# A change to a kernel

A Trainium2 kernel in raw Bass. Each change is traced through the code before it is run; then its result is given, and at the end why.

## The inputs

From the reference program:

~~~python
D_MODEL = 1024
BATCH = 1
SEQ = 512
DEPTH = 1
N_META = 16
BLOCK_Q = 128
EPS = 1e-6
NEG_INF = -1e30
SSM_WIDTH = D_MODEL // 2
SSM_GROUP = 16
SSM_GROUPS = SSM_WIDTH // SSM_GROUP
SSM_STATE = 64
DT_MIN = 1e-3
DT_MAX = 1e-1
ATT_HEADS = 4
QK_DIM = 64
V_DIM = 2 * QK_DIM
ATT_WIDTH = ATT_HEADS * V_DIM
QK_COLS = ATT_HEADS * 2 * QK_DIM
IN_COLS = SSM_WIDTH + 2 * QK_COLS + ATT_WIDTH + 2 * D_MODEL
SPLITS = (SSM_WIDTH,
          SSM_WIDTH + QK_COLS,
          SSM_WIDTH + 2 * QK_COLS,
          SSM_WIDTH + 2 * QK_COLS + ATT_WIDTH,
          SSM_WIDTH + 2 * QK_COLS + ATT_WIDTH + D_MODEL)
D_FF = ((8 * D_MODEL // 3 + 127) // 128) * 128
CONV_W = 3
DEPTH_2 = 2
CHUNK = 64
D_MIX = D_MODEL
GROUP_W = D_MIX // 4
NORM_EPS = 1e-6
MASK_VALUE = -1e30
GATE_FLOOR = 1e-20
A_KERNEL = 31
B_HEADS = 4
B_DK = GROUP_W // B_HEADS
B_DV = GROUP_W // B_HEADS
C_HEADS = 4
C_HEADDIM = GROUP_W // C_HEADS
C_GROUPS = 2
C_STATE = 128
C_CONV = 4
D_HEADS = 4
D_Q_RANK = 256
def setup_inputs(seed=0):
    out = dict(first_inputs(seed))
    for name, value in second_inputs(seed + 1).items():
        if name != "x":
            out[name + "_2"] = value
    return out
def setup_inputs(seed=0):
    import zlib
    import numpy as np
    out = dict(_drawn_inputs(seed))
    spreads = {}
    factors = {'ssm_a_re': 8.0,
     'ssm_a_im': 2.803,
     'ssm_log_dt': 2.808,
     'ssm_b_re': 3.942,
     'ssm_b_im': 3.935,
     'ssm_c_re': 3.981,
     'ssm_c_im': 3.941,
     'ssm_glu_b': 8.0,
     'q_norm_g': 4.218,
     'k_norm_g': 4.335,
     'subln_g': 3.981,
     'conv_b': 6.959,
     'post_norm_g_2': 3.042,
     'a_dw_b_2': 4.817,
     'a_ln_g_2': 8.0,
     'a_ln_b_2': 8.0,
     'a_pw_b_2': 5.95,
     'b_norm_g_2': 6.365,
     'c_norm_g_2': 3.848,
     'd_qa_g_2': 8.0,
     'd_kva_g_2': 8.0}
    for name, (base, spread) in spreads.items():
        noise = np.random.default_rng([zlib.crc32(name.encode()), seed]).standard_normal(out[name].shape)
        drawn = base * np.exp(spread * noise) if base else spread * noise
        out[name] = jnp.asarray(drawn.astype(out[name].dtype))
    for name, factor in factors.items():
        out[name] = (out[name] * factor).astype(out[name].dtype)
    return out
~~~

## The kernel

This version passes the check below. Parts that the changes do not touch are left out, as marked.

~~~python
from contextlib import ExitStack
import numpy as np
import concourse.bass as bass
from concourse import mybir
F32 = mybir.dt.float32
I32 = mybir.dt.int32
ACT = mybir.ActivationFunctionType
ALU = mybir.AluOpType
AX = mybir.AxisListType
P = 128
D = 1024
KD = D // P
NMETA = 16
SEQ = 512
T = SEQ + NMETA
H = T // 2
# ... lines 17 to 21 left out
HEADS = 4
# ... lines 23 to 28 left out
NB4 = T // 4
S5A, S5B = 11, 12
QKR = 96
VEC1 = [("g1", 8), ("qg", 1), ("kg", 1), ("d", 4), ("glub", 4), ("g2", 8), ("cw0", NFF), ("cw1", NFF), ("cw2", NFF),
# ... lines 33 to 39 stand in the diff
    for name, n in table:
        out[name] = (at, at + n)
        at += n
# ... lines 43 to 45 left out
CC, NCC = columns(CONSTS)
# ... lines 47 to 54 left out
NSW = 2048
SWQ, SWR, SWK, SWV, SWP = 0, 768, 1024, 1280, 1536
# ... lines 57 to 59 left out
    def __call__(self, name, add=1):
# ... lines 61 to 64 left out
def build(nc, a, out):
    with ExitStack() as ctx:
        def sb(name, shape, dt=F32):
            return ctx.enter_context(nc.sbuf_tensor(name, shape, dt))
        SEMS = {}
# ... lines 70 to 72 left out
        PS = [ctx.enter_context(nc.psum_tensor(f"PS{p}", [P, 2, 512], F32)) for p in range(4)]
        for b in range(8):
            sem(f"ba{b}")
# ... lines 76 to 87 left out
        for name in ("par_in", "cst_in", "sc_far", "g_full", "ones_in", "eps_ready", "v_zero", "v_ready", "s5_dt", "ys_gelu",
                     "out_done", "dve_step", "act_step", "pool_step", "sq_ready", "rms_root", "hn_ready", "s5_x", "s5_ph",
                     "s5_ph_free", "s5_s", "s5_s_free", "s5_y", "trig_arg", "trig", "s5_in", "bb_raw", "bb", "cc", "s5_bt", "dk",
                     "toep_z", "toep_k", "toep", "x_again", "qk_sq", "qk_root", "qk_n", "sc_ready", "ex_ready", "w_comb", "wt_ready",
# ... lines 92 to 99 stand in the diff
        HN = sb("HN", [P, KD, T])
        R = sb("R", [P, T])
        PJ = sb("PJ", [P, NPROJ, T])
        V = sb("V", [P, 5, 512])
# ... lines 104 to 106 left out
        def c(name, lo=0, n=None, rows=P):
            s, e = CC[name]
            return cst[0:rows, s + lo:e if n is None else s + lo + n]
# ... lines 110 to 174 left out
        PJ2 = PJ[:].rearrange("p a b -> p (a b)")[:, 0:NPROJ * SEQ].rearrange("p (a b) -> p a b", a=NPROJ)
        HNf = HN[:].rearrange("p a b -> p (a b)")
        XK = X[:, :, NMETA:T]
        SW = V[:].rearrange("p a b -> p (a b)")[:, 0:NSW]
# ... lines 179 to 215 left out
        KRR = R[:, 0:SEQ]
# ... lines 217 to 229 left out
        CQ = PJ2[:, 18:20, :]
        WD = PJ2[:, 17:19, :].rearrange("p a b -> p (a b)").rearrange("p (a b c) -> p a b c", a=2, b=4)
        BT = PJ2[:, 17:19, :].rearrange("p a b -> p (a b)").rearrange("p (t c) -> p t c", t=4)
        QR = PJ2[:, 20:24, :]
        KF = PJ2[:, 24:28, :]
        rr = slice(64, QKR)
        def bank(b):
            return PS[b // 2][:, b % 2, :]
        def ps(p):
            return PS[p][:].rearrange("p a b -> p (a b)")
        def halves(p, rows=P):
# ... lines 241 to 276 left out
        def _(pe):
# ... lines 278 to 283 left out
                if counted:
                    n.base[f"free{p}"] = n.base.get(f"free{p}", 0) + 1
            def slot(k):
# ... lines 287 to 300 stand in the diff
                s, value = n.now("hn_ready")
                pe.wait_ge(s, value - (KD - 1 - b))
            pe.wait_ge(SEMS["ones_in"], 16)
            norm_sum()
            def proj(k, p, first=False):
                slot(k % 4)
                put(p)
                for h in range(2):
                    for b in range(KD):
                        if first and h == 0:
                            chunk_in(b)
                        ins = mm(PS[p][:, h, 0:H], ring[:, k % 4, b * P:b * P + P], HN[:, b, h * H:h * H + H],
# ... lines 313 to 349 left out
                    ins = nc.tensor.transpose(ps(p)[:, x * P:x * P + P], BB[:, g // 2, 8 * (g % 2) + x, :], c("ident"))
# ... lines 351 to 435 left out
                    ins = nc.tensor.transpose(o, WC[0:rows, t % 2, k0:k0 + P], c("ident", 0, rows, rows))
# ... lines 437 to 487 left out
                    ins = nc.tensor.transpose(ps(h)[:, t * P:t * P + rows], OR[0:rows, h * 5 + t, :], c("ident", 0, rows, rows))
# ... lines 489 to 503 left out
            for i in range(2):
                for k in range(WSLOTS):
                    s = (2 + k) % 4
                    slot(s)
                    for x in range(2):
                        p = 2 * (k % 2) + x
                        put(p)
                        for h in range(2):
                            for b in range(4):
                                src = PJ[:, (8 + b) if x == 0 else (4 + b), h * H:h * H + H]
                                ins = mm(PS[p][:, h, 0:H], ring[:, s, (4 * x + b) * P:(4 * x + b) * P + P], src,
# ... lines 515 to 519 left out
            for i in range(2):
                for k in range(WSLOTS):
# ... lines 522 to 524 left out
                    for h in range(2):
                        for b in range(KD):
                            ins = mm(PS[k][:, h, 0:H], ring[:, s, b * P:b * P + P], PJ[:, 12 + b, h * H:h * H + H],
                                     start=(b == 0), stop=(b == KD - 1))
# ... lines 529 to 535 stand in the diff
                    slot(s)
                    put(k)
                    for h in range(2 if k % 2 == 0 else 1):
                        for b in range(KD):
                            dst = PS[k][:, h, 0:257] if k % 2 == 0 else PS[k][:, 0, :]
                            src = HN[:, b, 14 + 257 * h:271 + 257 * h] if k % 2 == 0 else HN[:, b, NMETA:T]
# ... lines 542 to 567 left out
            def take(b):
                s, uses = n.now(f"bf{b}")
                if uses:
                    pe.wait_ge(s, uses)
                n(f"bf{b}")
            turned = [0]
            for l in range(LAYERS):
                take(0)
                for k in range(KD):
                    pe.wait_ge(*n("sq_ready"))
# ... lines 578 to 580 left out
                def part(j, lo=0, hi=KD):
# ... lines 582 to 585 left out
                    for i in range(lo, hi):
                        if j == 0:
                            chunk_in(i)
                        ins = mm(bank(b), ring[:, r, i * P:i * P + P], HN[:, i, 0:SEQ], start=(i == 0), stop=(i == KD - 1))
                        if i == 0:
                            freed(ins, (r - 1) % WSLOTS)
                    if hi == KD:
                        ins.then_inc(SEMS[f"ba{b}"], 1)
                def half(i):
                    part(10 + i // 2, 4 * (i % 2), 4 * (i % 2) + 4)
                def d_sums():
                    pe.wait_ge(*n("d_tok"))
                    take(2)
                    for b in range(2):
                        ins = mm(bank(2), c("ones"), SQD[:, b, :], start=(b == 0), stop=(b == 1))
                    ins.then_inc(SEMS["ba2"], 1)
# ... lines 602 to 618 stand in the diff
                        take(b)
                        mm(bank(b)[0:64], SW[:, hk:hk + 64], CK, start=True, stop=True).then_inc(SEMS[f"ba{b}"], 1)
                def d_values():
                    for x in range(2):
                        take(2 + x)
                        for t in (2 * x, 2 * x + 1):
                            ins = mm(bank(2 + x)[:, (t % 2) * 256:(t % 2) * 256 + 256], CK[:, t * P:t * P + P], SW[:, SWV:SWV + 256],
                                     start=True, stop=True)
                        ins.then_inc(SEMS[f"ba{2 + x}"], 1)
                def d_score(h, t):
                    b = 2 + t % 2
                    take(b)
                    mm(bank(b)[:, 0:t * P + P], QF[0:QKR, h, t * P:t * P + P], KF[0:QKR, h, 0:t * P + P],
                       start=True, stop=True).then_inc(SEMS[f"bd{b}"], 1)
                def d_turn(t):
# ... lines 634 to 638 left out
                        ins = nc.tensor.transpose(bank(4)[:, b * P:b * P + P], SD[:, t, b * P:b * P + P], c("ident"))
                    ins.then_inc(SEMS["d_tr"], 1)
# ... lines 641 to 646 left out
                def d_out():
                    pe.wait_ge(*n("d_mul"))
# ... lines 649 to 651 left out
                            ins = nc.tensor.transpose(bank(2 + cc)[:, t * P:t * P + P], OD[:, t, cc * P:cc * P + P], c("ident"))
                        ins.then_inc(SEMS[f"bd{2 + cc}"], 1)
                def b_diag():
                    pe.wait_ge(*n("b_mul"))
                    for cc in range(2):
                        take(6 + cc)
                        mm(bank(6 + cc), c("pair64"), MB[:, cc, :], start=True, stop=True).then_inc(SEMS[f"bd{6 + cc}"], 1)
                def b_level(i):
# ... lines 660 to 662 left out
                    for x in range(8):
                        cc, t = x // 4, x % 4
                        for hh in range(2):
# ... lines 666 to 669 left out
                            if x == 7:
                                ins.then_inc(SEMS[f"bd{6 + hh}" if i < 4 else f"ba{6 + hh}"], 1)
                def b_values():
                    pe.wait_ge(*n("b_tok"))
                    for x in range(2):
# ... lines 675 to 677 left out
                            ins = nc.tensor.transpose(bank(6 + x)[:, y * P:y * P + P], PJ2[:, 4 + cc, t * P:t * P + P], c("ident"))
                        ins.then_inc(SEMS[f"ba{6 + x}"], 1)
                def b_keys():
                    pe.wait_ge(*n("b_mul"))
                    for x in range(2):
# ... lines 683 to 685 left out
                            ins = nc.tensor.transpose(bank(6 + x)[:, y * P:y * P + P], BK[:, cc, t * P:t * P + P], c("ident"))
                        ins.then_inc(SEMS[f"ba{6 + x}"], 1)
# ... lines 688 to 711 left out
                def b_sums():
                    pe.wait_ge(*n("b_tok"))
                    for cc in range(2):
                        take(4 + cc)
                        mm(bank(4 + cc), c("pair64"), SQB[:, cc, :], start=True, stop=True).then_inc(SEMS[f"ba{4 + cc}"], 1)
# ... lines 717 to 736 left out
                def c_decay():
                    pe.wait_ge(*n("c_mul"))
                    for h in range(4):
                        take(2 + h)
                        mm(bank(2 + h), c("sel4", h * P, P, 4), AC4[0:4, :], start=True, stop=True).then_inc(SEMS[f"ba{2 + h}"], 1)
# ... lines 742 to 753 left out
                            ins = nc.tensor.transpose(bank(b0 + x)[:, y * P:y * P + P], PJ2[:, src + cc, t * P:t * P + P], c("ident"))
# ... lines 755 to 762 left out
                def c_states():
                    pe.wait_ge(*n("c_mul"))
                    pe.wait_ge(*n("c_tok"))
# ... lines 766 to 772 left out
                def c_out():
                    pe.wait_ge(*n("c_mul", 2))
# ... lines 775 to 786 left out
                def c_sums():
                    pe.wait_ge(*n("c_tok"))
                    for g in range(2):
                        take(4 + g)
                        mm(bank(4 + g), c("ones"), SQC[:, g, :], start=True, stop=True).then_inc(SEMS[f"ba{4 + g}"], 1)
                part(0)
                part(1)
                part(2)
                part(3)
# ... lines 796 to 805 stand in the diff
                d_query(2)
                d_query(3)
                part(7)
# ... lines 809 to 813 left out
                pe.wait_ge(*n("d_tok"))
# ... lines 815 to 894 left out
                take(2)
                for i in range(KD):
                    j = NPROJ + i
                    slot(j % WSLOTS)
                    take(j % 2)
                    for x, src in enumerate((24, 25, 26, 27, 20, 21, 22, 23)):
                        if i == 0 and x % 2 == 0:
                            pe.wait_ge(*n("y_done"))
                        b = src - 20
                        ins = mm(bank(j % 2), ring[:, j % WSLOTS, b * P:b * P + P], PJ2[:, src, :], start=(x == 0), stop=(x == KD - 1))
# ... lines 905 to 914 stand in the diff
            n = Tally("act", act, SEMS)
            af = nc.scalar.activation
# ... lines 917 to 919 left out
            def mark(name):
                act.drain().then_inc(SEMS[name], 1)
# ... lines 922 to 924 left out
            def norm(src, ready, nb=2, width=H):
                log_exp()
                for k in range(KD):
                    ready(k)
                    af(HN[:, k, 0:nb * width], src[:, k, :], ACT.Square).then_inc(SEMS["sq_ready"], 1)
                root(nb, width)
            def root(nb=2, width=H):
# ... lines 932 to 934 left out
                af(R[:, 0:nb * width], R[:, 0:nb * width], ACT.Exp, scale=-0.5).then_inc(SEMS["rms_root"], 1)
# ... lines 936 to 938 left out
            for k in range(KD):
                act.wait_ge(SEMS[f"x_in{k}"], 16)
                af(HN[:, k, :], X[:, k, :], ACT.Square).then_inc(SEMS["sq_ready"], 1)
# ... lines 942 to 948 left out
            af(DK.rearrange("p a (i n) -> p a i n", i=4),
               MG[:, :, 4].rearrange("p (i a) -> p a i", a=4).unsqueeze(3).broadcast_to([P, 4, 4, NB4]),
               ACT.Copy).then_inc(SEMS["dk"], 1)
            log_exp()
            def evac1(name, dst):
                p = BANK[name]
                act.wait_ge(*n(f"act_full{p}"))
                af(two(PJ[:, dst, :]), halves(p), ACT.Copy).then_inc(SEMS[f"free{p}"], 1)
# ... lines 957 to 959 left out
            def sqroot(name, j):
                p = BANK[name]
                act.wait_ge(*n(f"act_full{p}"))
                af(two(RT[:, j, :]), halves(p), ACT.Ln, bias=epsc[:, 0:1], scale=1.0 / 64).then_inc(SEMS[f"free{p}"], 1)
                step(act.drain())
                af(RT[:, j, :], RT[:, j, :], ACT.Exp, scale=-0.5).then_inc(SEMS["qk_root"], 1)
# ... lines 966 to 1009 left out
            for a_ in range(4):
                for r in range(2):
                    p = BANK[f"x{a_}{'ri'[r]}"]
                    act.wait_ge(*n(f"act_full{p}"))
                    af(two(XS[:, a_, r, :]), halves(p), ACT.Copy).then_inc(SEMS[f"free{p}"], 1)
# ... lines 1015 to 1041 left out
            for k in range(2):
                act.wait_ge(*n(f"act_full{k}"))
                af(two(PJ[:, 12 + k, :]), halves(k), ACT.Tanh, scale=0.5).then_inc(SEMS[f"free{k}"], 1)
            def queries(h):
                af(QS[:, :], PJ[:, h + 4, :], ACT.Copy)
                af(KS[:, :], PJ[:, h + 8, :], ACT.Copy).then_inc(SEMS["qst"], 1)
# ... lines 1048 to 1052 left out
            def gate(k, h):
                act.wait_ge(*n("g_full"))
                af(PJ[:, 12 + k, h * H:h * H + H], PS[h][:, 1, 0:H], ACT.Tanh, scale=0.5).then_inc(SEMS[f"g_free{h}"], 1)
# ... lines 1056 to 1063 left out
            def turned(t):
# ... lines 1065 to 1068 left out
                af(WT[0:NMETA, 0, 0:rows], PS[3][0:NMETA, 1, 0:rows], ACT.Copy).then_inc(SEMS["wt_ready"], 1)
            def weighed(h, t):
# ... lines 1071 to 1074 left out
                af(OR[0:rows, h * 5 + t, :], PS[1][0:rows, 0, 0:P], ACT.Copy, scale=rs).then_inc(SEMS["free1"], 1)
# ... lines 1076 to 1110 left out
            af(st[:, OS:OS + 5 * HEADS], st[:, OS:OS + 5 * HEADS], ACT.Exp, scale=-0.5).then_inc(SEMS["o_root"], 1)
            gate(15, 1)
            for h in range(HEADS):
                act.wait_ge(*n(f"act_full{h}"))
                af(PJ[:, h + 4, 0:NMETA], ps(h)[:, 0:NMETA], ACT.Copy, scale=lamc[:, 6:7])
                af(PJ[:, h + 4, NMETA:T], ps(h)[:, P:P + SEQ], ACT.Copy, scale=lamc[:, 6:7]).then_inc(SEMS[f"free{h}"], 1)
            for m in range(4):
                act.wait_ge(*n(f"act_full{m}"))
                af(two(TH[:, m, :]), halves(m), ACT.Tanh, scale=0.5, bias=glub2[:, m:m + 1]).then_inc(SEMS["glu_th"], 1)
            log_exp()
            for i in range(2):
                for k in range(WSLOTS):
                    act.wait_ge(*n("h_ready"))
                    af(HN[:, i * 4 + k, :], X[:, i * 4 + k, :], ACT.Square).then_inc(SEMS["sq_ready"], 1)
            root()
            nc.scalar.preload_act_table_set("gelu_apprx_tanh_and_others")
            for i in range(NFF // 2):
                for m in range(2):
                    act.wait_ge(*n(f"act_full{2 * m}"))
                    af(FA[:, :].rearrange("p (a b) -> p a b", a=2), PS[2 * m][:, :, 0:257], ACT.Copy).then_inc(SEMS["ffa"], 1)
# ... lines 1131 to 1135 left out
            def full(b):
                act.wait_ge(*n(f"ba{b}"))
            def released(ins, b):
                ins.then_inc(SEMS[f"bf{b}"], 1)
            for l in range(LAYERS):
                log_exp()
                for k in range(KD):
                    if l == 0:
                        act.wait_ge(SEMS["x1_ready"], k // 2 + 1)
                    else:
                        act.wait_ge(*n(f"x2_{'eo'[k % 2]}"))
                    af(HN[:, k, 0:SEQ], XK[:, k, :], ACT.Square).then_inc(SEMS["sq_ready"], 1)
                full(0)
                ins = af(R[:, 0:SEQ], bank(0), ACT.Ln, bias=epsc[:, 0:1], scale=1.0 / D)
                released(ins, 0)
                step(act.drain())
                af(R[:, 0:SEQ], R[:, 0:SEQ], ACT.Exp, scale=-0.5).then_inc(SEMS["rms_root"], 1)
                def evac(j, dst, func=ACT.Copy):
                    full(j % 2)
                    released(af(PJ2[:, dst, :], bank(j % 2), func, scale=1.0 if func == ACT.Copy else 0.5), j % 2)
                def evac_sq(j, dst, x):
                    full(j % 2)
                    af(SQD[:, x, :], bank(j % 2), ACT.Square)
                    released(af(PJ2[:, dst, :], bank(j % 2), ACT.Copy), j % 2)
                def evac_gate(j, dst, x):
# ... lines 1161 to 1172 stand in the diff
                    x = SD[:, t, 0:t * P + P]
                    af(x, x, ACT.Exp, bias=sd[:, t:t + 1], scale=-1.0, accum_out=sd[:, 4 + t:5 + t])
                    mark("d_ex")
                def d_turned(t):
                    act.wait_ge(*n("d_tr"))
                    af(WD[:, t % 2, 0:t + 1, :], bank(4)[:, 0:t * P + P].rearrange("p (a b) -> p a b", b=P), ACT.Copy)\
                        .then_inc(SEMS["d_wt"], 1)
                def b_rect(i):
                    m = 1 << i
                    act.wait_ge(SEMS["b_zero"], 1)
                    full(6)
                    full(7)
                    for b in range(P // (2 * m)):
                        r0 = 2 * m * b
                        ins = af(BS[r0:r0 + m, :, :, r0 + m:r0 + 2 * m],
                                 PS[3][r0:r0 + m].rearrange("p h (x q) -> p h x q", x=8)[:, :, :, m * b:m * b + m], ACT.Copy)
                    released(ins, 6)
                    mark("bf7")
                    mark("b_act")
                def c_tanh(m):
                    act.wait_ge(*n("c_dve"))
                    af(PJ2[:, 10 + m, :], CX[:, m % 3, :], ACT.Tanh).then_inc(SEMS["c_th"], 1)
                evac_sq(0, 18, 0)
# ... lines 1196 to 1202 stand in the diff
                full(3)
                released(af(RD[:, 1, :], bank(3), ACT.Ln, bias=epsc[:, 0:1], scale=1.0 / P), 3)
                step(act.drain())
                af(RD[:, :, :], RD[:, :, :], ACT.Exp, scale=-0.5).then_inc(SEMS["d_root"], 1)
                evac(4, 6)
                evac(5, 7)
                act.wait_ge(*n("c_dve"))
# ... lines 1210 to 1218 stand in the diff
                af(LB[:, 4:6], LB[:, 4:6], ACT.Tanh, scale=0.5).then_inc(SEMS["b_act"], 1)
                evac(6, 8, ACT.Tanh)
                query(2)
                query(3)
                evac(7, 9, ACT.Tanh)
                mark("a_act")
                for g in range(2):
                    for x in range(2):
                        b = 4 + 2 * g + x
                        full(b)
                        released(af(KF[0:64, 2 * g + x, :], bank(b)[0:64], ACT.Copy), b)
                for x in range(2):
                    full(2 + x)
                    released(af(VD[:, 2 * x:2 * x + 2, :].rearrange("p a b -> p (a b)"), bank(2 + x), ACT.Copy), 2 + x)
# ... lines 1233 to 1238 left out
                for h in range(HEADS):
# ... lines 1240 to 1266 left out
                    if h == 2:
# ... lines 1268 to 1271 left out
                        af(RA, RA, ACT.Exp, scale=-0.5).then_inc(SEMS["a_act"], 1)
# ... lines 1273 to 1293 left out
                    if h == 2:
                        c_tanh(1)
                        act.wait_ge(*n("a_dve"))
                        af(SQA[:, :, :], CA[:, :, :], ACT.Tanh, scale=0.5).then_inc(SEMS["a_act"], 1)
# ... lines 1298 to 1319 left out
                act.wait_ge(*n("c_dve"))
                af(WCOL[:, :, :], WCOL[:, :, :], ACT.Exp).then_inc(SEMS["c_act"], 1)
                evac_gate(23, 27, 3)
                mark("gate_th")
                act.wait_ge(*n("c_dve"))
                af(DD[:, :, :], DD[:, :, :], ACT.Exp).then_inc(SEMS["c_act"], 1)
                act.wait_ge(*n("b_dve"))
                af(SQB[:, :, :], ACC[:, :, :], ACT.Square).then_inc(SEMS["b_tok"], 1)
                act.wait_ge(*n("g_used"))
# ... lines 1329 to 1334 left out
                af(RB[:, :, :], RB[:, :, :], ACT.Exp, scale=-0.5).then_inc(SEMS["b_act"], 1)
                evac_gate(25, 25, 1)
                mark("gate_th")
                act.wait_ge(*n("g_used"))
                evac_gate(26, 22, 2)
                log_exp()
                act.wait_ge(*n("c_dve"))
                af(SQC[:, :, :], YC[:, :, :], ACT.Square).then_inc(SEMS["c_tok"], 1)
# ... lines 1343 to 1346 left out
                af(RC[:, :, :], RC[:, :, :], ACT.Exp, scale=-0.5).then_inc(SEMS["c_act"], 1)
# ... lines 1348 to 1350 left out
                for i in range(KD):
                    full(i % 2)
                    af(PJ2[:, i, :], bank(i % 2), ACT.Square).then_inc(SEMS["y_sq"], 1)
# ... lines 1354 to 1357 left out
                af(R[:, 0:SEQ], R[:, 0:SEQ], ACT.Exp, scale=-0.5).then_inc(SEMS["rms_root"], 1)
        @block.gpsimd
        def _(pool):
# ... lines 1361 to 1394 left out
            def wide(x, m):
                return x.unsqueeze(1).broadcast_to([QKR - 64, m, SEQ])
            for l in range(LAYERS):
                if l == 0:
                    pool.wait_ge(SEMS["o_norm"], 1)
                    pool.dma_start(PAR2[:, :, :], a["par2"]).then_inc(SEMS["par2_in"], 16)
                    pool.dma_start(SW[:, :], a["small"][0]).then_inc(SEMS["small_in"], 16)
# ... lines 1402 to 1408 stand in the diff
                for h in range(HEADS):
                    pool.wait_ge(*n("d_qe"))
                    tt(QF[rr, h, :], QF[rr, h, :], COS[rr, :], ALU.mult)
                    step(tt(QR[rr, h, :], QR[rr, h, :], SIN[rr, :], ALU.mult))
                    tt(QF[rr, h, :], QF[rr, h, :], QR[rr, h, :], ALU.add).then_inc(SEMS["d_q"], 1)
                pool.wait_ge(*n("d_q", HEADS))
                pool.wait_ge(*n("c_acb"))
                pool.wait_ge(*n("c_x", 6))
                for g in range(2):
                    x = PJ2[:, 14 + g, :].unsqueeze(1).broadcast_to([P, 2, SEQ])
# ... lines 1419 to 1421 left out
                if l + 1 < LAYERS:
                    pool.wait_ge(*n("w2_free"))
                    pool.dma_start(SW[:, :], a["small"][l + 1]).then_inc(SEMS["small_in"], 16)
                for k in range(0, KD, 2):
                    pool.wait_ge(*n("yo"))
                    tt(XK[:, k, :], XK[:, k, :], PJ2[:, 8 + k, :], ALU.add).then_inc(SEMS["x2_e"], 1)
                pool.wait_ge(*n("x2_e", KD // 2))
        @block.vector
        def _(dve):
# ... lines 1431 to 1433 left out
            def link(ins):
                ins.then_inc(SEMS["dve_step"], 1)
                dve.wait_ge(*n("dve_step"))
            def mark(name):
                dve.drain().then_inc(SEMS[name], 1)
            def post(name):
                dve.sem_inc(SEMS[name], 1)
# ... lines 1441 to 1448 left out
            def norm(x, gain, width, t0=0):
                dve.wait_ge(*n("rms_root"))
                for k in range(KD):
                    stt(HN[:, k, 0:width], x[:, k, :], gain(k), R[:, 0:width], ALU.mult, ALU.mult).then_inc(SEMS["hn_ready"], 1)
# ... lines 1453 to 1547 left out
            for a_ in range(4):
                pr, pi = PH[:, a_ % 2, 0, :], PH[:, a_ % 2, 1, :]
                xr, xi = XS[:, a_, 0, :], XS[:, a_, 1, :]
                t0, t1 = T2[:, 0, :], T2[:, 1, :]
# ... lines 1552 to 1582 left out
            def scores(h, t):
# ... lines 1584 to 1587 left out
                for j in range(2):
# ... lines 1589 to 1593 left out
                    stt(SX[0:rows, t % 3, j, 0:main], c("dist", SEQ - P + NMETA - q0, main, rows), slope,
                        PS[2 + j][0:rows, 0, 0:main], ALU.mult, ALU.add).then_inc(SEMS[f"free{2 + j}"], 1)
# ... lines 1596 to 1628 left out
            tt(OR[:, :, :], OR[:, :, :], o.unsqueeze(2).broadcast_to([P, 5 * HEADS, P]), ALU.mult).then_inc(SEMS["o_norm"], 1)
# ... lines 1630 to 1634 left out
            for i in range(2):
                for k in range(WSLOTS):
# ... lines 1637 to 1640 left out
                    stt(g, g, 1.0, halves(p), ALU.add, ALU.mult).then_inc(SEMS[f"free{p}"], 1)
                    dve.wait_ge(*n(f"dve_full{p + 1}"))
                    stt(two(JK2[:, :]), two(PJ[:, m + 20, :]), 1.0, halves(p + 1), ALU.add, ALU.mult)\
# ... lines 1644 to 1646 left out
            post("mix_ready")
            for i in range(2):
                for k in range(WSLOTS):
                    dve.wait_ge(*n(f"dve_full{k}"))
                    if i == 0 and k == 0:
                        dve.wait_ge(SEMS["x_again"], 16 * KD)
# ... lines 1653 to 1658 stand in the diff
                    def col(name):
                        return par1[:, bass.ds(i * 2 + (m + V1[name][0]), 1)]
                    dve.wait_ge(*n("ffa"))
# ... lines 1662 to 1667 left out
                    tt(hid[:, i * 2 + m, :], GL[:, :], PS[2 * m + 1][:, 0, :], ALU.mult).then_inc(SEMS[f"free{2 * m + 1}"], 1)
                    join()
            post("hid_done")
# ... lines 1671 to 1685 left out
            for p in range(4):
                dve.wait_ge(*n(f"dve_full{p}"))
                x = X[:, 2 * p:2 * p + 2, NMETA:T]
                tt(x, x, PS[p][:, :, :], ALU.add).then_inc(SEMS["x1_ready"], 1)
# ... lines 1690 to 1692 left out
            def released(ins, b):
                ins.then_inc(SEMS[f"bf{b}"], 1)
            dve.wait_ge(SEMS["par2_in"], 16)
            for l in range(LAYERS):
# ... lines 1697 to 1702 left out
                dve.wait_ge(*n("d_misc"))
                link(ts(DT4, PJ2[0:4, 16, :], v2(l, "dtb", rows=4), None, ALU.add))
                stt(R[0:4, 0:SEQ], DT4, -1.0, DT4, ALU.mult, ALU.max).then_inc(SEMS["c_dve"], 1)
# ... lines 1706 to 1708 left out
                stt(CK, CK, v2(l, "kvg"), RD[:, 1, :], ALU.mult, ALU.mult).then_inc(SEMS["d_mul"], 1)
                dve.wait_ge(*n("c_act"))
# ... lines 1711 to 1713 left out
                v.tensor_tensor_scan(AC4, c("keep", 0, SEQ, 4), AC4, 0.0, ALU.mult, ALU.add).then_inc(SEMS["c_mul"], 1)
# ... lines 1715 to 1726 left out
                    released(v.tensor_tensor_reduce(SD[:, t, 0:w_], bank(2 + t % 2)[:, 0:w_], c("mlamask", SEQ - w_, w_), 1.0, 3.0e38,
                                                    ALU.add, ALU.min, sd[:, t:t + 1]), 2 + t % 2)
# ... lines 1729 to 1791 left out
                def b_end():
# ... lines 1793 to 1798 left out
                    stt(z, z, 0.5, ACC[:, :, :], ALU.mult, ALU.mult).then_inc(SEMS["y_done"], 1)
# ... lines 1800 to 1820 left out
                def a_end():
# ... lines 1822 to 1824 left out
                    stt(z, z, 0.5, SQA[:, :, :], ALU.mult, ALU.mult).then_inc(SEMS["y_done"], 1)
                def conv(m):
                    dve.wait_ge(*n("c_in"))
# ... lines 1828 to 1840 left out
                def c_gate():
                    dve.wait_ge(*n("gate_th"))
                    z = PJ2[:, 20:22, :]
                    stt(z, GT[0], 1.0, z, ALU.add, ALU.mult).then_inc(SEMS["g_used"], 1)
                def d_gate():
                    dve.wait_ge(*n("gate_th"))
                    z = PJ2[:, 26:28, :]
                    stt(z, GT[1], 1.0, z, ALU.add, ALU.mult).then_inc(SEMS["g_used"], 1)
                dcol, acol = COL[:, :, 0:4], COL[:, :, 4:8]
                def c_seg():
# ... lines 1851 to 1859 left out
                    tt(d16, d16, c("causal").unsqueeze(1).broadcast_to([P, 16, P]), ALU.add).then_inc(SEMS["c_dve"], 1)
                def c_wide():
                    dve.wait_ge(*n("c_act"))
# ... lines 1863 to 1872 left out
                def c_score():
                    dve.wait_ge(*n("c_act"))
# ... lines 1875 to 1892 left out
                def c_outs():
# ... lines 1894 to 1897 left out
                    stt(YC[:, :, :], YC[:, :, :], 0.5, PJ2[:, 20:22, :], ALU.mult, ALU.mult).then_inc(SEMS["c_dve"], 1)
                def c_end():
                    dve.wait_ge(*n("c_act"))
                    for g in range(2):
                        ins = stt(PJ2[:, 20 + g, :], YC[:, g, :], v2(l, "cng", g), RC[:, g, :], ALU.mult, ALU.mult)
                    ins.then_inc(SEMS["y_done"], 1)
# ... lines 1904 to 1927 left out
                if l == 0:
                    dve.wait_ge(SEMS["b_zero"], 1)
# ... lines 1930 to 1994 left out
                c_outs()
                b_end()
# ... lines 1997 to 2002 stand in the diff
                    link(stt(PJ2[:, 9 + k, :], HNY[:, k + 1, :], v2(l, "post", k + 1), R[:, 0:SEQ], ALU.mult, ALU.mult))
                    tt(XK[:, k + 1, :], XK[:, k + 1, :], PJ2[:, 9 + k, :], ALU.add).then_inc(SEMS["x2_o"], 1)
def chunks(w, cols):
    w = w[:, cols]
    return w.reshape(w.shape[0] // P, P, w.shape[1]).transpose(1, 0, 2).reshape(P, -1)
def slices(lo, n):
    return [slice(lo + P * k, lo + P * k + P) for k in range(n)]
def table(spec, values):
    out = np.zeros((P, sum(n for _, n in spec)), np.float32)
# ... lines 2012 to 2018 left out
def layout(x):
    f = {k: np.asarray(v) for k, v in x.items()}
    z = {}
    z["xT"] = np.ascontiguousarray(np.concatenate([f["meta_tokens"], f["x"][0]], 0).T).reshape(KD, P, T)
    w = f["w_in"][0]
    slots = [chunks(w, s) for s in slices(0, 12)]
    wv = w[:, 1536:2048].reshape(KD, P, 512)
    slots += [wv[2 * k:2 * k + 2].transpose(1, 0, 2).reshape(P, 1024) for k in range(4)]
# ... lines 2027 to 2031 left out
    up = f["w_up"][0]
    for a_, b_ in zip(slices(0, NFF), slices(NFF * P, NFF)):
# ... lines 2034 to 2045 stand in the diff
        slots += [chunks(w2, s) for s in slices(c0, 6)]
        for o in (c0 + 772, c0 + 1444, 6 * 256, 512):
            slots += two(o)
        wo2 = f["w_out_2"][l].reshape(4, 256, D)[[2, 0, 1, 3]].reshape(D, D)
        slots += [chunks(wo2, s) for s in slices(0, 8)]
    z["wst"] = np.stack(slots)
    s5w = np.zeros((P, 5, 16, 32), np.float32)
    for k in range(16):
        for g2 in range(2):
# ... lines 2055 to 2057 left out
            s5w[st_, 2, k, ch] = f["ssm_c_re"][0, 2 * k + g2].T
            s5w[st_, 3, k, ch] = f["ssm_c_im"][0, 2 * k + g2].T
        for s_ in range(4):
            for j in range(32):
                s5w[32 * s_ + j, 4, k, j] = f["ssm_d"][0].reshape(-1)[32 * k + j]
    z["s5w"] = s5w.reshape(P, 5, 512)
    def cols(v):
        return v.reshape(-1, P).T
    z["par1"] = table(VEC1, {
        "g1": cols(f["norm1_g"][0]), "qg": np.tile(f["q_norm_g"][0], 2)[:, None], "kg": np.tile(f["k_norm_g"][0], 2)[:, None],
        "d": cols(f["ssm_d"][0].reshape(-1)), "glub": cols(f["ssm_glu_b"][0]), "g2": cols(f["norm2_g"][0]),
        "cw0": cols(f["conv_w"][0, 0]), "cw1": cols(f["conv_w"][0, 1]), "cw2": cols(f["conv_w"][0, 2]),
        "cb": cols(f["conv_b"][0]), "are": cols(f["ssm_a_re"][0].reshape(-1)), "aim": cols(f["ssm_a_im"][0].reshape(-1)),
# ... lines 2071 to 2080 stand in the diff
    mla[:64, SEQ - 64:] = -NEG
    sel4 = np.zeros((P, 4, P))
    for k in range(4):
        sel4[k, k] = 1.0
    invf = np.zeros((P, 1))
    invf[64:96, 0] = np.tile(np.float32(10000.0) ** (-np.arange(0, 32, 2, dtype=np.float32) / np.float32(32)), 2)
    keep = np.ones((P, SEQ))
    keep[:, ::P] = 0.0
    lvl = np.zeros((P, 4, 64))
    for i in range(4):
        for q in range(64):
# ... lines 2092 to 2098 stand in the diff
        pw = f["a_pw_w_2"][l].reshape(2, P, 2, P)
        par = table(VEC2, {
            "pre": cols(f["pre_norm_g_2"][l]), "post": cols(f["post_norm_g_2"][l]),
            "dww": np.concatenate([f["a_dw_w_2"][l], np.zeros((1, 256), np.float32)]).reshape(32, 2, P).transpose(2, 1, 0).reshape(P, 64),
            "dwb": cols(f["a_dw_b_2"][l]), "lng": cols(f["a_ln_g_2"][l]), "lnb": cols(f["a_ln_b_2"][l]), "pwb": cols(f["a_pw_b_2"][l]),
            "lbl": cols(f["b_lb_logits_2"].reshape(-1)), "bng": cols(f["b_norm_g_2"][l]), "ccw": cols(f["c_conv_w_2"][l].reshape(-1)),
            "ccb": cols(f["c_conv_b_2"][l]), "dtb": f["c_dt_bias_2"][l][:, None], "alog": f["c_a_log_2"][l][:, None],
# ... lines 2106 to 2112 stand in the diff
    z["par2"] = np.stack(par2, 1)
    z["pos"] = np.broadcast_to(f["positions_2"].astype(np.int32), (P, SEQ)).copy()
    sgn = np.ones((P, 1))
# ... lines 2116 to 2122 stand in the diff
    return z
def kernel(**inputs):
    import concourse.bacc as bacc
# ... lines 2126 to 2132 left out
    return np.ascontiguousarray(r.results[0]["outT"].reshape(D, SEQ).T)[None]
~~~

## The check

Each version is built for the chip and then run in the instruction-level simulator with its race detector on. The run must end, and the outputs must be finite and agree with the reference within bounds. A version can fail by a data race, a semaphore race, a deadlock, NaN or inf, wrong values, a read of memory that it has not written, or a refusal by the build. The simulator fills memory that was never written with NaN and refuses most reads of bytes that still belong to an earlier tile.

## Change 1, to the kernel above

~~~diff
--- before.py
+++ after.py
@@ -33,7 +33,7 @@
         ("cb", NFF), ("are", 16), ("aim", 16), ("ldt", 16), ("subg", 1), ("lam", 256)]
 VEC2 = [("pre", 8), ("post", 8), ("dww", 2 * (TAPS + 1)), ("dwb", 2), ("lng", 2), ("lnb", 2), ("pwb", 2), ("lbl", 4),
         ("bng", 2), ("ccw", 24), ("ccb", 6), ("dtb", 1), ("alog", 1), ("dsk", 2), ("cng", 2), ("qag", 2), ("kvg", 1), ("isl", 1)]
-CONSTS = [("ident", P), ("ones", P), ("pair64", P), ("mult", 28), ("lvl", 256), ("rot", P), ("dist", T), ("mlamask", SEQ), ("causal", P),
+CONSTS = [("ident", P), ("ones", P), ("pair64", P), ("mult", 28), ("lvl", 256), ("dist", T), ("mlamask", SEQ), ("causal", P),
           ("negslope", HEADS + 1), ("invf", 1), ("sgn", 1), ("sel4", 4 * P), ("keep", SEQ)]
 def columns(table):
     at, out = 0, {}
@@ -92,8 +92,8 @@
                      "o_root", "o_norm", "glu_th", "ys_ready", "mix_ready", "h_ready", "ffa", "ffc", "ffg", "hid_done", "small_in",
                      "b_tok", "a_sq", "gate_th", "c_th", "c_x", "c_acb", "c_cme", "d_root", "d_qe", "d_trig_arg", "d_trig", "d_q",
                      "d_sc", "d_ex", "d_wt", "yo", "y_sq", "pos_in", "qst", "a_act", "a_dve", "a_mul", "b_act", "b_dve", "b_mul",
-                     "b_zero", "c_act", "c_dve", "c_in", "c_mul", "c_tok", "d_kr", "d_misc", "d_mul", "d_tok", "d_tr", "g_used",
-                     "par2_in", "w2_free", "x1_ready", "x2_e", "x2_o", "y_done", "g_free0", "g_free1"):
+                     "b_zero", "c_act", "c_dve", "c_in", "c_mul", "c_tok", "d_misc", "d_mul", "d_tok", "d_tr", "g_used",
+                     "par2_in", "w2_free", "x1_ready", "x2_e", "x2_o", "y_done", "sq_sum", "y_sum", "g_free0", "g_free1"):
             sem(name)
         ring = sb("ring", [P, WSLOTS, 1024])
         X = sb("X", [P, KD, T])
@@ -287,14 +287,16 @@
                 pe.wait_ge(*n(f"w_ready{k}", 16))
             def freed(ins, k):
                 ins.then_inc(SEMS[f"w_free{k}"], 1)
-            def norm_sum(t0=0, halves=2, width=H):
+            def norm_sum(added=0):
                 put(0, False)
-                for h in range(halves):
-                    for k in range(KD):
-                        if h == 0:
-                            pe.wait_ge(*n("sq_ready"))
-                        ins = mm(PS[0][:, h, 0:width], c("ones"), HN[:, k, t0 + h * width:t0 + (h + 1) * width],
-                                 start=(k == 0), stop=(k == KD - 1))
+                for k in range(added, KD):
+                    if k == added and added:
+                        pe.wait_ge(*n("sq_sum"))
+                        n("sq_ready", KD - 1)
+                    else:
+                        pe.wait_ge(*n("sq_ready"))
+                    for h in range(2):
+                        ins = mm(PS[0][:, h, 0:H], c("ones"), HN[:, k, h * H:(h + 1) * H], start=(k == added), stop=(k == KD - 1))
                 ins.then_inc(SEMS["act_full0"], 1)
                 n("hn_ready", KD)
             def chunk_in(b):
@@ -529,7 +531,7 @@
                             if h == 0 and b == 0:
                                 freed(ins, (s - 1) % 4)
                     ins.then_inc(SEMS[f"dve_full{k}"], 1)
-            norm_sum()
+            norm_sum(KD - 2)
             for i in range(NFF // 2):
                 for k in range(WSLOTS):
                     s = (2 + k) % 4
@@ -602,17 +604,17 @@
                     take(3)
                     mm(bank(3), c("ones"), SQD[:, 2, :], start=True, stop=True).then_inc(SEMS["ba3"], 1)
                 def d_query(h):
-                    x, y = (6, 7) if h % 2 == 0 else (2, 3)
+                    x = (6, 7, 2, 3)[h]
                     take(x)
                     for b in range(2):
                         ins = mm(bank(x)[0:QKR], SW[:, SWQ + (2 * h + b) * QKR:SWQ + (2 * h + b + 1) * QKR], CQ[:, b, :],
                                  start=(b == 0), stop=(b == 1))
                     ins.then_inc(SEMS[f"ba{x}"], 1)
-                    take(y)
+                def d_swapped():
+                    take(5)
                     for b in range(2):
-                        ins = mm(bank(y)[64:96], SW[:, SWR + (2 * h + b) * 32:SWR + (2 * h + b + 1) * 32], CQ[:, b, :],
-                                 start=(b == 0), stop=(b == 1))
-                    ins.then_inc(SEMS[f"ba{y}"], 1)
+                        ins = mm(bank(5), SW[:, SWR + b * P:SWR + b * P + P], CQ[:, b, :], start=(b == 0), stop=(b == 1))
+                    ins.then_inc(SEMS["ba5"], 1)
                 def d_keys(g):
                     for x in range(2):
                         b, hk = 4 + 2 * g + x, SWK + (2 * g + x) * 64
@@ -796,10 +798,9 @@
                 d_sums()
                 part(4)
                 part(5)
-                take(4)
-                mm(bank(4), c("rot"), PJ2[:, 16, :], start=True, stop=True).then_inc(SEMS["ba4"], 1)
                 pe.wait_ge(*n("small_in", 16))
                 pe.wait_ge(*n("d_mul"))
+                d_swapped()
                 d_query(0)
                 d_query(1)
                 part(6)
@@ -905,10 +906,9 @@
                         if x == 0:
                             freed(ins, (j - 1) % WSLOTS)
                     ins.then_inc(SEMS[f"ba{j % 2}"], 1)
-                    if i:
-                        pe.wait_ge(*n("y_sq"))
-                        mm(bank(2), c("ones"), PJ2[:, i - 1, :], start=(i == 1), stop=False)
-                pe.wait_ge(*n("y_sq"))
+                pe.wait_ge(*n("y_sum"))
+                mm(bank(2), c("ones"), PJ2[:, KD - 2, :], start=True, stop=False)
+                pe.wait_ge(*n("y_sq", KD))
                 mm(bank(2), c("ones"), PJ2[:, KD - 1, :], start=False, stop=True).then_inc(SEMS["ba2"], 1)
         @block.scalar
         def _(act):
@@ -1161,12 +1161,15 @@
                     full(j % 2)
                     af(GT[x // 2][:, x % 2, :], bank(j % 2), ACT.Tanh, scale=0.5)
                     released(af(PJ2[:, dst, :], bank(j % 2), ACT.Copy), j % 2)
+                def swapped():
+                    full(5)
+                    for h in range(HEADS):
+                        ins = af(QR[rr, h, :], bank(5)[32 * h:32 * h + 32], ACT.Copy, scale=-(QKR ** -0.5))
+                    released(ins, 5)
                 def query(h):
-                    x, y = (6, 7) if h % 2 == 0 else (2, 3)
+                    x = (6, 7, 2, 3)[h]
                     full(x)
                     released(af(QF[0:QKR, h, :], bank(x)[0:QKR], ACT.Copy, scale=-(QKR ** -0.5)), x)
-                    full(y)
-                    released(af(QR[rr, h, :], bank(y)[rr], ACT.Copy, scale=-(QKR ** -0.5)), y)
                     mark("d_qe")
                 def d_exps(t):
                     act.wait_ge(*n("d_sc"))
@@ -1196,7 +1199,9 @@
                 evac_sq(1, 19, 1)
                 evac_sq(2, 17, 2)
                 mark("d_tok")
-                evac(3, 16)
+                full(1)
+                af(PJ2[:, 16, :], bank(1), ACT.Copy)
+                released(af(KRR[rr, :], bank(1)[96:128], ACT.Copy), 1)
                 mark("d_misc")
                 full(2)
                 released(af(RD[:, 0, :], bank(2), ACT.Ln, bias=epsc[:, 0:1], scale=1.0 / 256), 2)
@@ -1210,9 +1215,7 @@
                 step(af(R[0:4, 0:SEQ], R[0:4, 0:SEQ], ACT.Exp, scale=-1.0))
                 af(LB2[0:4, 0:1], v2(l, "alog", rows=4), ACT.Exp)
                 af(R[0:4, 0:SEQ], R[0:4, 0:SEQ], ACT.Ln, bias=epsc[0:4, 2:3]).then_inc(SEMS["c_act"], 1)
-                full(4)
-                released(af(KRR[rr, :], bank(4)[rr], ACT.Copy), 4)
-                mark("d_kr")
+                swapped()
                 query(0)
                 query(1)
                 act.wait_ge(*n("b_dve"))
@@ -1402,7 +1405,6 @@
                     nc.gpsimd.memset(BS[:, :, :, :], 0.0).then_inc(SEMS["b_zero"], 1)
                     pool.wait_ge(SEMS["b_zero"], 1)
                 pool.wait_ge(*n("d_misc"))
-                pool.wait_ge(*n("d_kr"))
                 tt(PJ2[rr, 16, :], PJ2[rr, 16, :], COS[rr, :], ALU.mult)
                 step(tt(KRR[rr, :], KRR[rr, :], SIN[rr, :], ALU.mult))
                 tt(KF[rr, :, :], wide(PJ2[rr, 16, :], HEADS), wide(KRR[rr, :], HEADS), ALU.add)
@@ -1653,6 +1655,14 @@
                     x = two(X[:, i * 4 + k, :])
                     stt(x, halves(k), 0.5, x, ALU.mult, ALU.add).then_inc(SEMS[f"free{k}"], 1)
                     mark("h_ready")
+                    done = i * 4 + k
+                    if done == 0:
+                        n("sq_ready", KD)
+                    if done:
+                        dve.wait_ge(*n("sq_ready"))
+                    if done > 1:
+                        link(tt(HN[:, done - 1, :], HN[:, done - 1, :], HN[:, done - 2, :], ALU.add))
+            post("sq_sum")
             norm(X[:, :, :], lambda k: v1("g2", k), T)
             for i in range(NFF // 2):
                 for m in range(2):
@@ -1997,6 +2007,12 @@
                 d_end()
                 c_end()
                 a_end()
+                dve.wait_ge(*n("y_sq"))
+                for k in range(1, KD - 1):
+                    dve.wait_ge(*n("y_sq"))
+                    link(tt(PJ2[:, k, :], PJ2[:, k, :], PJ2[:, k - 1, :], ALU.add))
+                post("y_sum")
+                n("y_sq")
                 dve.wait_ge(*n("rms_root"))
                 for k in range(0, KD, 2):
                     stt(PJ2[:, 8 + k, :], HNY[:, k, :], v2(l, "post", k), R[:, 0:SEQ], ALU.mult, ALU.mult).then_inc(SEMS["yo"], 1)
@@ -2034,12 +2050,14 @@
         slots += [chunks(up, a_), chunks(up, b_)]
     slots += list(f["w_down"][0].reshape(NFF, P, D))
     c0 = 7 * 256
+    swap = np.r_[16:32, 0:16]
     for l in range(LAYERS):
         w2 = f["w_in_2"][l]
         two = lambda o: [chunks(w2, s) for s in slices(o, 2)]
         misc = np.zeros((D, P), np.float32)
         misc[:, 0:4] = w2[:, c0 + 768:c0 + 772]
         misc[:, 64:96] = w2[:, c0 + 1412:c0 + 1444]
+        misc[:, 96:128] = misc[:, 64:96][:, swap]
         slots += two(c0 + 1028) + [chunks(w2, slice(c0 + 1284, c0 + 1412)), chunks(misc, slice(0, P))]
         for o in (0, 256, 3 * 256 + 256, 3 * 256, 3 * 256 + 512):
             slots += two(o)
@@ -2071,10 +2089,6 @@
         "ldt": cols(np.repeat(f["ssm_log_dt"][0], 64)), "subg": f["subln_g"][0][:, None],
         "lam": np.broadcast_to(np.concatenate([f[k][0] for k in ("lam_q1", "lam_k1", "lam_q2", "lam_k2")])[None], (P, 256))})
     r = np.arange(P)[:, None]
-    rot = np.zeros((P, P), np.float32)
-    for k in range(16):
-        rot[64 + 16 + k, 64 + k] = 1.0
-        rot[64 + k, 64 + 16 + k] = 1.0
     dist = r - (np.arange(T)[None] - (SEQ - P + NMETA))
     tri = np.where(r[:64 * 0 + P] <= np.arange(P)[None], 0.0, NEG)
     mla = np.zeros((P, SEQ))
@@ -2092,7 +2106,6 @@
             b, m = q >> i, 1 << i
             lvl[2 * m * b:2 * m * b + m, i, q] = 1.0
     small, par2 = [], []
-    swap = np.r_[16:32, 0:16]
     for l in range(LAYERS):
         qb = f["d_qb_w_2"][l].reshape(2, P, 4, QKR)
         kvb = f["d_kvb_w_2"][l].reshape(P, 4, 2, 64)
@@ -2106,7 +2119,7 @@
             "dsk": cols(np.repeat(f["c_d_2"][l], 64)), "cng": cols(f["c_norm_g_2"][l]), "qag": cols(f["d_qa_g_2"][l]),
             "kvg": cols(f["d_kva_g_2"][l]), "isl": np.full((P, 1), float(l), np.float32)})
         small.append(np.concatenate([
-            qb.transpose(1, 2, 0, 3).reshape(P, -1), qb[..., 64:][..., swap].transpose(1, 2, 0, 3).reshape(P, -1),
+            qb.transpose(1, 2, 0, 3).reshape(P, -1), qb[..., 64:][..., swap].transpose(1, 0, 2, 3).reshape(P, -1),
             kvb[:, :, 0].reshape(P, -1), kvb[:, :, 1].reshape(P, -1), pw.transpose(1, 2, 0, 3).reshape(P, -1)], 1))
         par2.append(par)
     z["small"] = np.stack(small)
@@ -2116,7 +2129,7 @@
     sgn[64:80] = -1.0
     z["cst"] = table(CONSTS, {
         "ident": np.eye(P), "ones": np.ones((P, P)), "pair64": np.kron(np.eye(2), np.ones((64, 64))),
-        "mult": np.broadcast_to(np.r_[0:5, 0:S5B, 0:S5A].astype(np.float32)[None], (P, 28)), "rot": rot, "lvl": lvl.reshape(P, 256),
+        "mult": np.broadcast_to(np.r_[0:5, 0:S5B, 0:S5A].astype(np.float32)[None], (P, 28)), "lvl": lvl.reshape(P, 256),
         "dist": np.where(dist >= 0, dist, -NEG), "mlamask": mla, "causal": tri,
         "negslope": np.broadcast_to(-2.0 ** (-8.0 * np.arange(1, HEADS + 2) / HEADS)[None], (P, HEADS + 1)), "invf": invf, "sgn": sgn,
         "sel4": sel4.reshape(P, 512), "keep": keep})
~~~

### Trace

1. Hunks in order.
- CONSTS: the `rot` columns go.
- Semaphores: `d_kr` goes, `sq_sum` and `y_sum` come.
- PE `norm_sum(added)`: k becomes the outer loop over PS[0] banks 0 and 1; HN chunks before `added` are skipped.
- The second call becomes `norm_sum(KD - 2)`.
- PE `d_query`: one bank per head (6, 7, 2, 3); new `d_swapped` on bank 5.
- PE: the `rot` matmul on bank 4 goes.
- PE tail: one matmul on PJ2 6 after `y_sum`, one on PJ2 7.
- ACT: `swapped`, shorter `query`, evacuation of j=3 also into KRR, `d_kr` mark removed.
- Pool: `d_kr` wait removed.
- DVE: running sums in HN and in PJ2.
- Host: misc columns 96:128, layout of the swapped query weights, `rot` removed, `swap` moved up.

2. First `norm_sum()`, added = 0. `if k == added and added` is false for k=0, so each k waits `sq_ready` 1..8. Banks h=0 and h=1 each get start at k=0 and stop at k=7. The Trainium skill's PSUM page says `first_mm` clears bits only in its own bank, so alternating two banks is safe. The last matmul (k=7, h=1) carries `act_full0`, and matmuls complete in program order.

3. Second norm on DVE. At done=0, `n("sq_ready", KD)` moves the tally past the first 8. done=1 waits 9 and adds nothing. done=2 waits 10 (squares 0 and 1) and does HN1 += HN0. done=4 waits 12 and does HN3 += HN2. done=7 waits 15 (squares 0..6) and does HN6 += HN5. Thus HN6 holds the sum of 0..6. Each addition is inside `link`, so the next reads settled data, and `post("sq_sum")` follows the last link's wait.

4. Second norm on PE. k=6 waits `sq_sum` 1, then the tally goes 8 to 15 by `n("sq_ready", KD - 1)`; k=7 waits 16. Start is at k=6 and stop at k=7. Chunk 7 is the raw square, so the total is complete. The layer loop then goes on from 17, which matches ACT's 16 increments before it.

5. Can this cycle? DVE at done=k waits for square k-1; ACT's square k-1 waits for the `h_ready` that `mark("h_ready")` issued one trip before. ACT waits for nothing later in that loop. PE's second four output tiles need `free{k}`, which the `stt` gives before the new wait. `put(0, False)` needs the release at done=4. No cycle. `norm` overwrites HN only after `rms_root`, hence after PE's reads of HN6 and HN7.

6. Tail on DVE: one wait at `y_sq` 1, then k=1..6 wait 2..7, with PJ2[k] += PJ2[k-1], each linked. PJ2 6 is the sum of 0..6; `post("y_sum")`; the extra `n("y_sq")` makes 8 per layer, so layer 1 starts at 9. PE waits `y_sum` l+1, then `n("y_sq", KD)` gives 8 or 16. `take(2)` stands before the loop, and start and stop are on the two matmuls.

7. Is the tail a deadlock? DVE reaches it after `b_end`, `d_end`, `c_end` and `a_end`, the producers next to it of `y_done`, so PE can run its eight tiles. ACT squares each on `ba0` or `ba1`; DVE follows. ACT's later wait for bank 2 follows its eighth `y_sq`. No cycle. The next layer's ACT writes to PJ2 0..7 come after DVE's x2 updates, hence after these adds.

8. Bank accounting. Bank 4 loses one `take`, one `ba4`, one `full(4)` and one release together. Bank 5 gains `take(5)`, `ba5`, `full(5)` and a release on the last of four copies. Banks 6, 7, 2, 3 have one use each instead of two. PE order is swapped, q0, q1, part 6, q2, q3, part 7; ACT order is swapped, query 0, query 1, evac 6, query 2, query 3, evac 7. Banks 2 and 3 are first released by the two RD logarithms. First use of bank 5 in layer 0 comes after PE has seen eight `sq_ready`, whose squares waited up to `x1_ready` 4, so the DVE reads of PS are over.

9. Query values. SWR is 768 and two blocks of 128 end at 1024 = SWK. `transpose(1, 0, 2, 3)` gives p, b, h, j, so the column is b*128 + 32h + j, and matmul row 32h + j belongs to head h. `swapped` copies rows 32h..32h+31 into QR[64:96, h] with the same scale as before. CQ is ready by the `d_mul` wait ahead of `d_swapped`; SW by `small_in`.

10. Are the shifted copies legal? Input starts at 0, 32, 64 or 96 and output at 64, 32 partitions each: one quadrant on each side. fp32 PSUM is read by ScalarE, and the operand's partitions come from dim 0. The skill's Vector page treats input and output start quadrants as separate; it states no ban for ScalarE. No refusal follows.

11. Key rotation values. `rot` gave out[64+k] = x[80+k] and out[80+k] = x[64+k]. Misc column 96+j holds column 64+swap[j]: j=0 gives 80, j=16 gives 64. Since the projection is linear, rows 96:128 of bank 1 equal the old result. The column count stays 128. `swap` is defined before both its uses.

12. KRR is R, and ACT now writes R[64:96] much sooner. Is R still being read by DVE's `norm`? j=0 waits in `chunk_in` for every `hn_ready` chunk, so `ba1` of j=3 implies all the `stt` reads ended; closed. ACT's first read of bank 1 has no release, the second has, in FIFO order. The later R work is on rows 0:4.

13. Removed `d_kr`. Pool now needs only `d_misc`, a drain mark after both copies, so PJ2[rr,16] and KRR are written. PE no longer reads PJ2 16, so Pool's in-place product has no reader to overtake; DVE reads rows 0:4 only. `d_qe` for head 0 follows `swapped` and a drain, so QR is complete for all heads.

14. Pool may now write KF (PJ2 24:28, rows 64:96) before `d_sums` has read SQD. Where SQD lies, and where COS and SIN are made, is left out. The printed ACT lines between the `d_misc` and old `d_kr` marks hold no trigonometry, so that removed wait ordered none from ACT. The printed evacuations of that span go to 6 and 7, so nothing printed collides with KF. QR's early write also meets no printed user of 20:24.

15. Other users of removed names: `rot` leaves CONSTS, its table value and its one printed reader; `d_kr` leaves its mark and wait. Semaphores rise by one net; the full count cannot be formed. SBUF shrinks by 512 bytes per partition.

16. No fault was found. The riskiest new access is Pool's earlier use of KRR and KF, closed for KRR by `mark("d_misc")` after the copy, with the unseen placement of SQD as the remaining doubt. The forecast is a pass.

Verdict before the run: it passes the check (chance of passing: 82 in 100).

### Result

The version passed the check. It also gave the right result on a Trainium2 chip.

## Why change 1 passed

A near version failed with a data race:

~~~text
RaceCondition: Single-core race (core 0)
READ(HN) without proper synchronization with prior op WRITE(HN) which is Activation instruction #288, but this READ is only synchronized with Activation instructions through #286.
Prior Instruction I-5271 : ACT Activation wait:S[h_ready]>=2 out=[dt.float32@HN_set+528:[[4224, 128], [1, 528]]] in=[dt.float32@X_set+528:[[4224, 128], [1, 528]], 0, 1, 0] func=ActivationFunctionType.Square  update:S[sq_ready]++1
[cut]
~~~

From that version to this one:

~~~diff
--- before.py
+++ after.py
@@ -1657,4 +1657,6 @@
                     mark("h_ready")
                     done = i * 4 + k
+                    if done == 0:
+                        n("sq_ready", KD)
                     if done:
                         dve.wait_ge(*n("sq_ready"))
~~~

The easiest place to break is the new running sum of squares on DVE. `sq_ready` is counted up by ACT in both norms, and the first norm already leaves it at 8.

DVE's tally has to skip those 8. `n("sq_ready", KD)` at `done == 0` does that: done=1 waits for 9, done=2 for 10, done=7 for 15. At done=2, `tt(HN[:, done - 1, :], ...)` then reads HN1 only after ACT's second square of this norm.

The near version lacks those two lines. Its waits would be 1 to 7, all met by the first norm's squares. Its message names ACT's Square with `wait:S[h_ready]>=2`, writing `HN_set+528`, which is chunk 1, and says the READ is synchronized only through #286 while the write is #288. The printed part of the message does not name the reader; it is likely the done=2 addition. The rule that a wait on a value already reached by an earlier phase's increments does not order the waiter behind the later phase's increments comes from the code's counts, and the message confirms the missing order.

The rest of the chain holds: `link` settles each addition, `post("sq_sum")` follows the last, and PE skips with `n("sq_ready", KD - 1)` from 8 to 15, then waits for 16 for chunk 7.

The trace in hindsight. The forecast was right. Step 3 decided it: it gives the skip of 8 and the waits 9, 10 and 15, which recount correctly, and step 4 does the same for PE. Step 16 ranked the KRR and KF access as riskiest, while the near version broke at the `sq_ready` skip.

Step 12 is false in "The later R work is on rows 0:4": the layer's tail runs `af(R[:, 0:SEQ], R[:, 0:SEQ], ACT.Exp, scale=-0.5)` on all rows.

Step 14 rested on left-out lines for SQD, COS and SIN. Step 7 leaned on left-out `d_end` and final ACT lines. The pass shows no race or deadlock there in the simulator, and the separate chip run gave the right result.

To carry over. When an engine starts to wait on a semaphore that an earlier phase has already counted up, check that its tally first skips that phase's increments, and work out the first and last waited values.
